# A change to a kernel

A Trainium2 kernel in Tile for eight cores. Each change is traced through the code before it is run; then its result is given, and at the end why.

## The inputs

From the reference program:

~~~python
D_MODEL = 4096
BATCH = 1
SEQ = 256
DEPTH = 1
CTX_LEN = 256
GRID_W = 64
EPS = 1e-6
MLA_HEADS = 12
MLA_NOPE = 128
MLA_ROPE = 64
MLA_V = 128
MLA_Q_RANK = 1024
MLA_KV_RANK = 512
MLA_WIDTH = MLA_HEADS * MLA_V
MLA_SCALE = (MLA_NOPE + MLA_ROPE) ** -0.5
ROPE_BASE = 10000.0
Q_BLOCK = 128
ML_HEADS = 8
ML_DQK = 96
ML_DV = 192
ML_WIDTH = ML_HEADS * ML_DV
ML_CHUNK = 64
POOL_WINDOWS = (2, 4, 8, 16)
POOL_GROUPS = 4
POOL_GC = 256
POOL_WIDTH = POOL_GROUPS * POOL_GC
MIX_WIDTH = MLA_WIDTH + ML_WIDTH + POOL_WIDTH
IN_SIZES = (MLA_Q_RANK, MLA_KV_RANK, MLA_ROPE,
            ML_HEADS * ML_DQK, ML_HEADS * ML_DQK, ML_WIDTH, ML_WIDTH,
            2 * ML_HEADS, 2 * ML_HEADS, POOL_WIDTH, MIX_WIDTH)
IN_OFFSETS = tuple(int(v) for v in np.cumsum(IN_SIZES)[:-1])
N_IN = int(sum(IN_SIZES))
kernel_name = "hybrid_mla_mlstm_pool_dit"
_drawn_inputs = setup_float32
def setup_float32(seed: int = 0) -> dict:
    key = jax.random.key(0)
    ks = jax.random.split(key, 19)
    D = D_MODEL
    def nrm(k, shape, s):
        return jax.random.normal(k, shape, jnp.float32) * s
    return {
        "x": nrm(ks[0], (BATCH, SEQ, D), 1.0),
        "c": nrm(ks[1], (BATCH, D), 1.0),
        "ctx": nrm(ks[2], (BATCH, CTX_LEN, D), 1.0),
        "c_ctx": nrm(ks[3], (D,), 1.0),
        "norm_w": 1.0 + nrm(ks[4], (DEPTH, D), 0.05),
        "w_mod": nrm(ks[5], (DEPTH, D, 3 * D), 0.5 * D ** -0.5),
        "b_mod": nrm(ks[6], (DEPTH, 3 * D), 0.02),
        "w_in": nrm(ks[7], (DEPTH, D, N_IN), D ** -0.5),
        "q_norm_w": 1.0 + nrm(ks[8], (DEPTH, MLA_Q_RANK), 0.05),
        "kv_norm_w": 1.0 + nrm(ks[9], (DEPTH, MLA_KV_RANK), 0.05),
        "w_uq": nrm(ks[10], (DEPTH, MLA_Q_RANK, MLA_HEADS * (MLA_NOPE + MLA_ROPE)), MLA_Q_RANK ** -0.5),
        "w_ukv": nrm(ks[11], (DEPTH, MLA_KV_RANK, MLA_HEADS * (MLA_NOPE + MLA_V)), MLA_KV_RANK ** -0.5),
        "ml_b_i": nrm(ks[12], (DEPTH, 2, ML_HEADS), 0.1),
        "ml_b_f": jnp.linspace(3.0, 6.0, ML_HEADS, dtype=jnp.float32) + nrm(ks[13], (DEPTH, 2, ML_HEADS), 0.1),
        "ml_norm_w": 1.0 + nrm(ks[14], (DEPTH, ML_WIDTH), 0.05),
        "pool_w": nrm(ks[15], (DEPTH, POOL_GROUPS, POOL_GC, POOL_GC), POOL_GC ** -0.5),
        "pool_scale": 1.0 + nrm(ks[16], (DEPTH, POOL_WIDTH), 0.05),
        "w_out": nrm(ks[17], (DEPTH, MIX_WIDTH, D), MIX_WIDTH ** -0.5),
        "final_norm_w": 1.0 + nrm(ks[18], (D,), 0.05),
    }
def setup_float32(seed=0):
    import zlib
    import numpy as np
    out = dict(_drawn_inputs(seed))
    spreads = {}
    factors = {'norm_w': 5.162,
     'b_mod': 5.139,
     'q_norm_w': 8.0,
     'kv_norm_w': 8.0,
     'w_uq': 6.1,
     'ml_b_i': 64.0,
     'ml_norm_w': 55.576,
     'pool_scale': 8.0}
    for name, (base, spread) in spreads.items():
        noise = np.random.default_rng([zlib.crc32(name.encode()), seed]).standard_normal(out[name].shape)
        drawn = base * np.exp(spread * noise) if base else spread * noise
        out[name] = jnp.asarray(drawn.astype(out[name].dtype))
    for name, factor in factors.items():
        out[name] = (out[name] * factor).astype(out[name].dtype)
    return out
def setup_inputs():
    return {k: jnp.asarray(v).astype(jnp.bfloat16) for k, v in setup_float32(0).items()}
~~~

## The kernel

This version passes the check below. Parts that the changes do not touch are left out, as marked.

~~~python
import numpy as np
import ml_dtypes
from concourse import mybir
import concourse.bass as bass
from concourse.libnrt import ArmIdentity
from concourse.replica_groups import get_dma_mask_from_physical
A = mybir.AluOpType
F = mybir.ActivationFunctionType
AX = mybir.AxisListType
PE = mybir.EngineType.PE
POOL = mybir.EngineType.Pool
BF = mybir.dt.bfloat16
F32 = mybir.dt.float32
GROUPS = [list(range(8))]
PA = {ArmIdentity(k, n=128).logical: ArmIdentity(k, n=128).pa for k in range(128)}
EPS = 1e-6
MLA_SCALE = 192 ** -0.5
O_CQ, O_CKV, O_KR, O_MQ, O_MK, O_MV, O_MO, O_G, O_PU, O_Z = (
    0, 1024, 1536, 1600, 2368, 3136, 4672, 6208, 6240, 7264)
def input_shard_spec():
    k4 = ("core_b", "hbm")
    e8 = ("core_b", "hbm", "core_a")
# ... lines 23 to 44 left out
    tf = np.zeros((8, 128, nf), np.float32)
# ... lines 46 to 71 left out
        tf[r, 0, o] = 1
# ... lines 73 to 81 left out
def kernel(tc, ins, outs):
    nc = tc.nc
    tb, tf = host_tables()
    tbd = nc.inline_tensor(tb, name="tbl_b")
    tfd = nc.inline_tensor(tf, name="tbl_f")
    pid = nc.sync.partition_id()
    q4 = nc.sync.snap(pid // 4)
    e512 = nc.sync.snap((pid % 4) * 1024 + (pid // 4) * 512)
    out = outs[0]
    w_in = ins["w_in"][0].rearrange("(t p) n -> p t n", p=128)
# ... lines 92 to 94 left out
    with ExitStack() as es:
        cp = es.enter_context(tc.sbuf_pool(name="cp", bufs=1))
        wr = es.enter_context(tc.sbuf_pool(name="wr", bufs=5))
        tq = es.enter_context(tc.sbuf_pool(name="tq", bufs=4))
        sp = es.enter_context(tc.sbuf_pool(name="sp", bufs=2))
        rp = es.enter_context(tc.sbuf_pool(name="rp", bufs=1))
# ... lines 101 to 103 left out
        def ring(shape, name):
            return wr.tile(shape, BF, name=name, tag="w")
        def tmp(shape, dt, name, tag="d"):
            return tq.tile(shape, dt, name=name, tag=tag, bufs={"d": 4, "b": 1, "c": 1, "p": 2, "n": 1, "k": 1}[tag])
        def mm_ps(name, dt=F32, n=512):
            return pm.tile([128, n], dt, name=name, tag="mm")
        def aux_ps(shape, name, dt=F32):
            return pa.tile(shape, dt, name=name, tag="aux")
        mh = cp.tile([128, 1], F32, name="mh")
        nc.gpsimd.memset(mh[:], -0.5)
        def rsq(v):
            nc.gpsimd.tensor_tensor(v, v, mh[:].to_broadcast([128, v.shape[1]]), op=A.pow)
        ecnt = [0]
        def evac(o, i):
            ecnt[0] += 1
            if ecnt[0] % 2:
                nc.vector.tensor_copy(o, i)
            else:
                nc.scalar.copy(o, i)
        cc_in = cp.tile([128, 2, 32], BF, name="cc_in")
        nc.scalar.dma_start(out=cc_in[:, 0, :], in_=ins["c"][0].rearrange("(p t) -> p t", p=128))
        nc.scalar.dma_start(out=cc_in[:, 1, :], in_=ins["c_ctx"][:].rearrange("(p t) -> p t", p=128))
        cb = cp.tile([128, 642], BF, name="cb")
        nc.sync.dma_start(out=cb[:], in_=tbd[bass.ds(pid, 1), :, :].rearrange("o p f -> (o p) f"))
        ident, amat, ones = cb[:, 0:128], cb[:, 128:640], cb[:, 640:641]
        xt = ring([128, 4, 1024], "xt")
        nc.sync.dma_start(out=xt[:, 0:2, :], in_=ins["ctx"][0].rearrange("(t p) n -> p t n", p=128))
        nc.sync.dma_start(out=xt[:, 2:4, :], in_=ins["x"][0].rearrange("(t p) n -> p t n", p=128))
        nw = cp.tile([128, 8], BF, name="nw")
        nc.scalar.dma_start(out=nw[:], in_=ins["norm_w"][0].rearrange("(t p) -> p t", p=128))
        bm = cp.tile([128, 3, 4], BF, name="bm")
        for s in range(3):
            nc.sync.dma_start(out=bm[:, s, :], in_=ins["b_mod"][0, bass.ds(e512 + s * 4096, 512)].rearrange("(t p) -> p t", p=128))
        wm = []
        for c in range(8):
            t = ring([128, 4, 1024], f"wm{c}")
            for s in range(2):
                nc.sync.dma_start(out=t[:, :, s * 512:(s + 1) * 512], in_=w_mod[:, 4 * c:4 * c + 4, bass.ds(e512 + s * 4096, 512)])
            wm.append(t)
        cf = cp.tile([128, tf.shape[2]], F32, name="cf")
        nc.sync.dma_start(out=cf[:], in_=tfd[bass.ds(pid, 1), :, :].rearrange("o p f -> (o p) f"))
        identf = cf[:, 0:128]
        invc = cf[:, 128:384]
        cosq, sinq = cf[:, 384:448], cf[:, 448:512]
        cosk, sink = cf[0:64, 512:576], cf[0:64, 576:640]
        i2 = cf[0:2, 640:642]
        seld = [cf[0:2, 642:770], cf[0:2, 770:898]]
        al, be, d0, d1 = (cf[0:2, 898 + i:899 + i] for i in range(4))
        qnw = cp.tile([128, 1], BF, name="qnw")
        nc.scalar.dma_start(out=qnw[:], in_=ins["q_norm_w"][0].unsqueeze(1))
        kvw = cp.tile([64, 512], BF, name="kvw")
        nc.scalar.dma_start(out=kvw[:], in_=ins["kv_norm_w"][0].partition_broadcast(64))
        bi = cp.tile([2, 1], BF, name="bi")
        nc.scalar.dma_start(out=bi[:], in_=ins["ml_b_i"][0])
        bfg = cp.tile([2, 1], BF, name="bfg")
        nc.scalar.dma_start(out=bfg[:], in_=ins["ml_b_f"][0])
        mnw = cp.tile([128, 192], BF, name="mnw")
        nc.scalar.dma_start(out=mnw[:], in_=ins["ml_norm_w"][0].partition_broadcast(128))
        pw = cp.tile([128, 2, 128], BF, name="pw")
        nc.scalar.dma_start(out=pw[:], in_=ins["pool_w"][0, 0].rearrange("(t p) n -> p t n", p=128))
        psc = cp.tile([128, 1], BF, name="psc")
        nc.scalar.dma_start(out=psc[:], in_=ins["pool_scale"][0].unsqueeze(1))
        fnw = cp.tile([128, 512], BF, name="fnw")
        nc.scalar.dma_start(out=fnw[:], in_=ins["final_norm_w"][:].partition_broadcast(128))
        sag = rp.tile([128, 8, 4], F32, name="sag")
        modr = rp.tile([128, 2, 16], F32, name="modr")
        ra1 = rp.tile([128, 2304], F32, name="ra1")
        rcq = rp.tile([128, 1024], F32, name="rcq")
        rb1 = rp.tile([128, 4608], BF, name="rb1")
        cqa = rp.tile([128, 8, 258], BF, name="cqa")
        rc1 = rp.tile([128, 4096], F32, name="rc1")
        agP = rp.tile([128, 8, 256], BF, name="agP")
        fss = rp.tile([128, 2, 8], F32, name="fss")
        def v3(t, lo, a, b, p=128):
            t = t[:] if t.dtype == BF else t[:].bitcast(BF)
            return t[0:p, lo:lo + a * b].rearrange("p (a b) -> p a b", a=a)
        r1a = v3(ra1, 0, 4, 1152, 64).bitcast(F32)
        agA = v3(ra1, 0, 8, 384)
        r1c = v3(rcq, 0, 4, 512).bitcast(F32)
        r6 = v3(rcq, 0, 4, 384)
        agk, agM = v3(rb1, 0, 8, 576), v3(rb1, 0, 8, 512, 96)
        r2 = v3(rc1, 0, 4, 1184).bitcast(F32)
        r3, r4 = v3(rc1, 4736, 4, 768), rp.tile([128, 4, 768], BF, name="r4")
        r4 = r4[:]
        r5 = rp.tile([128, 4, 768], BF, name="r5")
        fo = [v3(rc1, 0, 8, 512), v3(rc1, 4096, 8, 512)]
        shared = [sag, modr, ra1, rcq, rb1, cqa, rc1, r5, agP, fss]
        cc = es.enter_context(tc.collective(replica_groups=GROUPS, shared_outs=[s[:] for s in shared] + [r4], sems=19))
        semn = [0]
        def nsem():
            semn[0] += 1
            return cc.sems[semn[0] - 1]
        def bcast(dst, src, block=False, **kw):
            s = nsem()
            inc = cc.remote_dma_broadcast_einops(dst, src, remote_sem=s, **kw)
            cc.wait_inc(s, inc, acquire=[dst], block_collective=block)
        def quad(dst, src, acq):
            sem = nsem()
            for arm in tc.SwitchCoreId([POOL], n=128):
                rank = arm.logical % 8
                base = arm.logical - rank
                qd, me = rank // 4, rank % 4
                tr = []
                for j in range(4):
                    s = (me + j) % 4
                    peer = PA[base + qd * 4 + s]
                    tr.append(bass.RemoteDMATransfer(
                        dma_engine_mask=0xF << (4 * j), src=src(s),
                        dst=bass.Dst(dst(me), rid=peer.rid, pnc=peer.pnc, write_sem=sem.sem)))
                cc.remote_dma_fused(tr)
            cc.wait_inc(sem, 16, acquire=acq)
        ss = cp.tile([128, 4], F32, name="ss")
        hY = cp.tile([128, 8, 512], F32, name="hY")
# ... lines 217 to 220 left out
        rst = cp.tile([128, 4], F32, name="rst")
# ... lines 222 to 236 left out
        th = cp.tile([128, 2, 32], F32, name="th")
        csil = cp.tile([128, 32, 4], BF, name="csil")
# ... lines 239 to 243 left out
        mps = p1.tile([128, 8, 4], F32, name="mps", tag="mod")
# ... lines 245 to 248 left out
        mods = cp.tile([128, 8, 2], F32, name="mods")
# ... lines 250 to 254 left out
        sem = nsem()
        for arm in tc.SwitchCoreId([POOL], n=128):
# ... lines 257 to 264 left out
            cc.remote_dma_fused(tr)
        cc.wait_inc(sem, 16, acquire=[modr[:]])
        ma = cp.tile([128, 8, 2], F32, name="ma")
        mr4 = modr[:].rearrange("p q (b c) -> p q b c", c=2)
# ... lines 269 to 271 left out
        for k in range(8):
            ht = tmp([128, 512], F32, "ht")
            for c in range(2):
                tok = slice(256, 512) if c == 0 else slice(0, 256)
                sc, sh = ma[:, k, c:c + 1], mr4[:, k // 4, k % 4, c:c + 1]
                nc.vector.tensor_scalar(ht[:, tok], hY[:, k, tok], sc, sh, op0=A.mult, op1=A.add)
            nc.scalar.copy(hv[:, k, 0, :], ht[:])
            nc.vector.tensor_tensor(hv[:, k, 1, :], ht[:], hv[:, k, 0, :], op=A.subtract)
        def load_w(name, *segs):
            n = sum(s[1] for s in segs)
            t = ring([128, 8, n], name)
            o = 0
            for col, width in segs:
                nc.sync.dma_start(out=t[:, :, o:o + width], in_=w_in[:, :, col if isinstance(col, slice) else bass.ds(col, width)])
                o += width
            return t
        def proj_t(ps, w, c0, m, tok, ls=(0,)):
            for k in range(8):
                for l in ls:
                    nc.tensor.matmul(ps, lhsT=w[:, k, c0:c0 + m], rhs=hv[:, k, l, tok], start=(k == 0 and l == ls[0]), stop=(k == 7 and l == ls[-1]))
        def proj_n(ps, w, c0, n, tt, ls=(0,)):
            for k in range(8):
                for l in ls:
                    nc.tensor.matmul(ps, lhsT=hv[:, k, l, tt * 128:(tt + 1) * 128], rhs=w[:, k, c0:c0 + n], start=(k == 0 and l == ls[0]), stop=(k == 7 and l == ls[-1]))
        ALL, LAT = slice(0, 512), slice(256, 512)
        HL = (0, 1)
        w1 = load_w("w_ckv", (slice(O_CKV, O_KR + 64), 576))
        w1b = load_w("w_cq", (q4 * 512 + O_CQ, 512))
        w2b = ring([128, 8, 400], "w_mk")
        nc.sync.dma_start(out=w2b[:, :, 0:384], in_=w_in[:, :, bass.ds(q4 * 384 + O_MK, 384)])
        gst = cp.tile([128, 8, 32], BF, name="gst")
        nc.sync.dma_start(out=gst[:], in_=w_in[:, :, O_G:O_G + 32])
        w2 = load_w("w_mq", (q4 * 384 + O_MQ, 384))
        w3 = [load_w(f"w_mv{i}", (q4 * 768 + (O_MV + 384 * i), 384)) for i in range(2)]
        wuq = ring([128, 8, 576], "wuq")
        nc.sync.dma_start(out=wuq[:], in_=ins["w_uq"][0].rearrange("(t p) n -> p t n", p=128))
        wukv = ring([128, 4, 768], "wukv")
        nc.sync.dma_start(out=wukv[:], in_=ins["w_ukv"][0].rearrange("(t p) n -> p t n", p=128))
        w5 = load_w("w_pu", (q4 * 512 + O_PU, 512))
        w5b = load_w("w_zp", (q4 * 512 + (O_Z + 3072), 512))
        w6 = [load_w(f"w_za{i}", (q4 * 768 + (O_Z + 384 * i), 384)) for i in range(2)]
        w4 = [load_w(f"w_mo{i}", (q4 * 768 + (O_MO + 384 * i), 384)) for i in range(2)]
        w4b = [load_w(f"w_zm{i}", (q4 * 768 + (O_Z + 1536 + 384 * i), 384)) for i in range(2)]
        pidt = nc.tensor.partition_id()
        tb0 = nc.tensor.snap((pidt // 4) * 256)
        s1 = sp.tile([128, 2176], F32, name="s1", tag="s")
        s1a = s1[:, 0:1152].rearrange("p (t n) -> p t n", t=2)
        s1c = s1[:, 1152:2176].rearrange("p (s t) -> p s t", s=4)
        pk = [[mm_ps("ps") for _ in range(2)] for _ in range(2)]
        for k in range(8):
            for l in HL:
# ... lines 323 to 331 left out
            ps = mm_ps("ps")
# ... lines 333 to 336 left out
        s2 = sp.tile([128, 4, 592], F32, name="s2", tag="s")
# ... lines 338 to 345 left out
            ps = mm_ps("ps")
# ... lines 347 to 354 left out
        rk = cp.tile([64, 1], F32, name="rk")
# ... lines 356 to 373 left out
        m1 = cp.tile([128, 576], BF, name="m1")
# ... lines 375 to 382 left out
        qnf = cp.tile([128, 1], F32, name="qnf")
        nc.vector.tensor_copy(qnf[:], qnw[:])
        cqd = cp.tile([128, 2, 258], BF, name="cqd")
# ... lines 386 to 394 left out
        for arm in tc.SwitchCoreId([POOL], n=128):
# ... lines 396 to 403 left out
            cc.remote_dma_fused(tr)
        cc.wait_inc(semq, 16, acquire=[cqa[:]], block_collective=True)
        for t in range(2):
            ps = mm_ps("ps")
# ... lines 408 to 410 left out
        s3 = sp.tile([128, 4, 768], BF, name="s3", tag="s")
        for t in range(4):
            for i in range(2):
                ps = mm_ps("ps")
# ... lines 415 to 417 left out
        ssq = cp.tile([128, 1], F32, name="ssq")
# ... lines 419 to 424 left out
            ps = mm_ps("ps")
# ... lines 426 to 432 left out
        def hb(tab):
            return tab.rearrange("p (i d) -> p i d", i=2).unsqueeze(1).to_broadcast([128, 3, 2, 32])
# ... lines 435 to 448 left out
        vv = cp.tile([128, 4, 384], BF, name="vv")
        wkh = wukv[:].rearrange("p k (h d) -> p k h d", h=3)
        for h in range(3):
            ps = mm_ps("ps")
# ... lines 453 to 458 left out
        ah = tmp([128, 4, 512], BF, "ah", "b")
        nc.vector.tensor_copy(ah[:].rearrange("p k (r t) -> p r k t", r=8), agk[:, :, 0:512].rearrange("p r (k l t) -> p r k l t", k=4, l=2)[:, :, :, 0, :])
        for s in range(4):
            ps = mm_ps("ps")
# ... lines 463 to 466 left out
        qT = cp.tile([128, 3, 4, 128], BF, name="qT")
        for h in range(3):
            tp = aux_ps([128, 4, 128], "tq", BF)
            for i in range(4):
                nc.tensor.transpose(tp[:, i, :], qnat[:, h, i, :], ident)
            evac(qT[:, h], tp[:])
        pT = []
        for h in range(3):
            sps = aux_ps([128, 512], f"sps{h}")
            mmq = [(qT[:, h, 0, :], kT[:, h, 0, :]), (qT[:, h, 0, :], kT[:, h, 1, :]), (qT[:, h, 1, :], kT[:, h, 0, :]),
                   (qT[:, h, 2, :], agk[:, :, 512:576]), (qT[0:64, h, 3, :], agk[0:64, :, 512:576])]
            for i, (l, r) in enumerate(mmq):
                nc.tensor.matmul(sps[:], lhsT=l, rhs=r, start=(i == 0), stop=(i == 4))
            mx = cp.tile([128, 1], F32, name=f"mx{h}")
# ... lines 481 to 483 left out
            ls = cp.tile([128, 1], F32, name=f"ls{h}")
# ... lines 485 to 488 left out
            for s in range(4):
                nc.tensor.transpose(tp[:, s, :], pr[:, s * 128:(s + 1) * 128], ident)
            pt = cp.tile([128, 4, 128], BF, name=f"pT{h}")
            evac(pt[:], tp[:])
            pT.append(pt)
        aps = aux_ps([128, 3, 128], "aps")
        for h in range(3):
            for s in range(4):
                nc.tensor.matmul(aps[:, h, :], lhsT=vv[:, s, h * 128:(h + 1) * 128], rhs=pT[h][:, s, :], start=(s == 0), stop=(s == 3))
        aT = cp.tile([128, 384], BF, name="aT")
        nc.scalar.copy(aT[:], aps[:].rearrange("p a b -> p (a b)"))
        s5t = sp.tile([128, 2048], BF, name="s5", tag="s")
        s5 = s5t[:, 0:1024].rearrange("p (g f) -> p g f", g=2)
        s5z = s5t[:, 1024:2048].rearrange("p (s t) -> p s t", s=4)
        for t in range(2):
            ps = mm_ps("ps")
            proj_n(ps[:], w5, 0, 512, 2 + t)
            evac(s5[:, :, t * 256:(t + 1) * 256], ps[:].rearrange("p (g f) -> p g f", g=2))
        for h in range(2):
            ps = mm_ps("ps")
            for i in range(2):
                proj_t(ps[:, i * 256:(i + 1) * 256], w5b, (2 * h + i) * 128, 128, LAT)
            evac(s5z[:, 2 * h:2 * h + 2, :], ps[:].rearrange("p (s t) -> p s t", s=2))
        quad(lambda m: r5[:, m, 0:512], lambda s: s5[:, s // 2, :], [r5[:, :, 0:512]])
        quad(lambda m: r5[:, m, 512:768], lambda s: s5z[:, s, :], [r5[:, :, 512:768]])
        t2 = tmp([128, 2, 592], F32, "t2", "c")
        nc.vector.tensor_tensor(t2[:], r2[:, 0:2, :], r2[:, 2:4, :], op=A.add)
        mks = tmp([128, 592], F32, "mks")
        nc.vector.tensor_tensor(mks[:], t2[:, 0, :], t2[:, 1, :], op=A.add)
        gi = aux_ps([2, 512], "gi")
        gf = aux_ps([2, 512], "gf")
        for t in range(4):
            nc.tensor.matmul(gi[:, t * 128:(t + 1) * 128], lhsT=mks[:, t * 100 + 96:t * 100 + 98], rhs=identf, start=True, stop=True)
# ... lines 522 to 528 left out
        qk = cp.tile([96, 2, 768], BF, name="qk")
# ... lines 530 to 534 left out
        def row(name, nn=512):
            return cp.tile([2, nn], F32, name=name)
# ... lines 537 to 546 left out
        cst = cp.tile([2, 2], F32, name="cst")
# ... lines 548 to 553 left out
        gc = cp.tile([2, 1], F32, name="gc")
# ... lines 555 to 559 left out
        nc.vector.tensor_scalar(Gf, Gf, d0, None, op0=A.mult)
# ... lines 561 to 569 left out
        gcol = cp.tile([128, 6, 2], F32, name="gcol")
# ... lines 571 to 574 left out
        EP = hv[:, :, 1, :].rearrange("p (d s) t -> p d s t", d=2)
# ... lines 576 to 588 left out
        vx = cp.tile([128, 4, 193], BF, name="vx")
# ... lines 590 to 592 left out
        for sh in range(2):
# ... lines 594 to 598 left out
            for i in range(2):
                s = 2 * sh + i
                for d in range(2):
                    lo, hi = (0, 256) if s < 2 else ((128 * (s - 2), 256) if d == 0 else (0, 128 * (s - 1)))
                    nc.vector.scalar_tensor_tensor(out=Pp[:, d, s, lo:hi], in0=st[:, i, lo:hi], scalar=96 ** -0.5, in1=Ee[:, d, s, lo:hi], op0=A.mult, op1=A.mult)
        hsum = cp.tile([128, 2, 192], F32, name="hsum")
        for t in range(2):
            hp = aux_ps([128, 2, 193], f"hp{t}")
            for d in range(2):
                ss_ = [0, 1] + ([2, 3][:t + 1] if d == 0 else [2, 3][t:])
                for n, s in enumerate(ss_):
                    nc.tensor.matmul(hp[:, d, :], lhsT=Pp[:, d, s, t * 128:(t + 1) * 128], rhs=vx[:, s, :], start=(n == 0), stop=(n == len(ss_) - 1))
            den = cp.tile([128, 2], F32, name=f"den{t}")
# ... lines 612 to 616 left out
        hss = cp.tile([128, 2], F32, name="hss")
        hjk = tmp([128, 2, 192], F32, "hjk")
        for t in range(2):
            nc.scalar.activation(out=hjk[:, t, :], in_=hsum[:, t, :], func=F.Square, accum_out=hss[:, t:t + 1])
        nc.vector.tensor_scalar(hss[:], hss[:], 1.0 / 192, EPS, op0=A.mult, op1=A.add)
        rsq(hss[:])
        s6 = sp.tile([128, 2, 2, 384], BF, name="s6", tag="s")
        for i in range(2):
            for j in range(3):
                ps = mm_ps("ps")
                proj_t(ps[:, 0:256], w6[i], j * 128, 128, LAT)
                evac(s6[:, i, :, j * 128:(j + 1) * 128], ps[:, 0:256].rearrange("p (h t) -> p h t", h=2))
        quad(lambda m: r6[:, m, :], lambda s: s6[:, s // 2, s % 2, :], [r6])
        s4 = sp.tile([128, 4, 768], BF, name="s4", tag="s")
        for i in range(2):
            for wi, (w, o) in enumerate(((w4[i], 0), (w4b[i], 384))):
                for t in range(2):
                    ps = mm_ps("ps")
                    proj_n(ps[:, 0:384], w, 0, 384, 2 + t)
                    evac(s4[:, 2 * i:2 * i + 2, o + t * 192:o + (t + 1) * 192], ps[:, 0:384].rearrange("p (s f) -> p s f", s=2))
        quad(lambda m: r4[:, m, :], lambda s: s4[:, s, :], [r4])
        nc.vector.tensor_tensor(r5[:, 0:2, 0:512], r5[:, 0:2, 0:512], r5[:, 2:4, 0:512], op=A.add)
        uu = tmp([128, 512], BF, "uu")
        nc.vector.tensor_tensor(uu[:], r5[:, 0, 0:512], r5[:, 1, 0:512], op=A.add)
        pld = tmp([128, 2, 256], BF, "pld")
        for c in range(2):
            ps = mm_ps("ps")
            for t in range(2):
                nc.tensor.matmul(ps[:, 0:256], lhsT=uu[:, t * 256 + c * 128:t * 256 + (c + 1) * 128], rhs=amat[:, t * 256:(t + 1) * 256], start=(t == 0), stop=(t == 1))
            nc.vector.tensor_tensor(pld[:, c, :], ps[:, 0:256], invc, op=A.mult)
        yps = aux_ps([128, 256], "yps")
        for c in range(2):
            nc.tensor.matmul(yps[:], lhsT=pw[:, c, :], rhs=pld[:, c, :], start=(c == 0), stop=(c == 1))
        def half_silu(z, tag):
            tz = tmp(list(z.shape), BF, "tz" + tag)
            nc.scalar.activation(out=tz[:], in_=z, func=F.Tanh, scale=0.5)
            nc.vector.scalar_tensor_tensor(out=z, in0=tz[:], scalar=1.0, in1=z, op0=A.add, op1=A.mult)
        nc.vector.tensor_tensor(r5[:, 0:2, 512:768], r5[:, 0:2, 512:768], r5[:, 2:4, 512:768], op=A.add)
        zp = cp.tile([128, 256], BF, name="zp")
        nc.vector.tensor_tensor(zp[:], r5[:, 0, 512:768], r5[:, 1, 512:768], op=A.add)
        half_silu(zp[:], "p")
        psh = cp.tile([128, 1], F32, name="psh")
        nc.vector.tensor_scalar(psh[:], psc[:], 0.5, None, op0=A.mult)
        mixP = cp.tile([128, 256], BF, name="mixP")
        nc.vector.scalar_tensor_tensor(out=mixP[:], in0=yps[:], scalar=psh[:], in1=zp[:], op0=A.mult, op1=A.mult)
        bcast(agP[:], mixP[:], repeat="R p f -> S p R f")
        nc.vector.tensor_tensor(r6[:, 0:2, :], r6[:, 0:2, :], r6[:, 2:4, :], op=A.add)
        za = cp.tile([128, 384], BF, name="za")
        nc.vector.tensor_tensor(za[:], r6[:, 0, :], r6[:, 1, :], op=A.add)
        half_silu(za[:], "a")
        mixA = cp.tile([128, 384], BF, name="mixA")
        nc.vector.scalar_tensor_tensor(out=mixA[:], in0=aT[:], scalar=0.5, in1=za[:], op0=A.mult, op1=A.mult)
        bcast(agA, mixA[:], block=True, repeat="R p f -> S p R f")
        nc.vector.tensor_tensor(r4[:, 0:2, :], r4[:, 0:2, :], r4[:, 2:4, :], op=A.add)
        oz = tmp([128, 768], BF, "oz")
        nc.vector.tensor_tensor(oz[:], r4[:, 0, :], r4[:, 1, :], op=A.add)
        toz = tmp([128, 768], F32, "toz", "c")
        nc.scalar.activation(out=toz[:], in_=oz[:], func=F.Tanh, scale=0.5)
        gz = tmp([128, 384], F32, "gz")
        nc.vector.scalar_tensor_tensor(out=gz[:], in0=toz[:, 384:768], scalar=1.0, in1=oz[:, 384:768], op0=A.add, op1=A.mult)
# ... lines 677 to 679 left out
        ym = cp.tile([128, 384], BF, name="ym")
# ... lines 681 to 683 left out
        for a in range(2):
            for t in range(2):
                nc.tensor.transpose(ymp[:, a, t, :], ym[:, t * 192 + a * 96:t * 192 + (a + 1) * 96], ident)
        mixM = cp.tile([96, 512], BF, name="mixM")
        nc.scalar.copy(mixM[:], ymp[:].rearrange("p a t f -> p (a t f)"))
        bcast(agM, mixM[:], repeat="R p f -> S p R f")
        wo_p = ring([128, 8, 512], "wo_p")
        nc.sync.dma_start(out=wo_p[:], in_=w_out[3072:4096, :].rearrange("(t p) n -> p t n", p=128))
        wo_a = [ring([128, 6, 512], f"wo_a{i}") for i in range(2)]
        for i in range(2):
            nc.sync.dma_start(out=wo_a[i][:], in_=w_out[768 * i:768 * (i + 1), :].rearrange("(t p) n -> p t n", p=128))
        wo_m = [ring([96, 8, 512], f"wo_m{i}") for i in range(2)]
        for i in range(2):
            nc.sync.dma_start(out=wo_m[i][:], in_=w_out[1536 + 768 * i:1536 + 768 * (i + 1), :].rearrange("(t p) n -> p t n", p=96))
        gps = p1.tile([128, 4, 2], F32, name="gps", tag="mod")
# ... lines 699 to 705 left out
        gt = cp.tile([128, 4], F32, name="gt")
# ... lines 707 to 719 left out
        fs1 = cp.tile([128, 2], F32, name="fs1")
        frs = cp.tile([128, 2], F32, name="frs")
        ov = out[0].rearrange("(t p) (m q c) -> t p q m c", p=128, m=4, q=2)
        for t in range(2):
            ps = mm_ps("ps")
            mms = [(agP[:, R, t * 128:(t + 1) * 128], wo_p[:, R, :]) for R in range(8)]
            mms += [(agA[:, 2 * gg + t, j * 128:(j + 1) * 128], wo_a[gg // 2][:, 3 * (gg % 2) + j, :]) for gg in range(4) for j in range(3)]
            mms += [(agM[:, R, a * 256 + t * 128:a * 256 + (t + 1) * 128], wo_m[R // 4][:, 2 * (R % 4) + a, :]) for R in range(8) for a in range(2)]
            for i, (l, r) in enumerate(mms):
                nc.tensor.matmul(ps[:], lhsT=l, rhs=r, start=(i == 0), stop=(i == len(mms) - 1))
            nc.vector.tensor_tensor(oT[:, t, :], ps[:], gb, op=A.mult)
            nc.vector.tensor_tensor(oT[:, t, :], oT[:, t, :], xo[:, t, :], op=A.add)
            nc.scalar.activation(out=ofin[:, t, :], in_=oT[:, t, :], func=F.Square, accum_out=fs1[:, t:t + 1])
            bcast(fss[:, t, :], fs1[:, t:t + 1], repeat="R p f -> S p (R f)")
            nc.vector.tensor_reduce(out=frs[:, t:t + 1], in_=fss[:, t, :], axis=AX.X, op=A.add)
# ... lines 735 to 741 left out
~~~

## The check

Each version is built for the chip and then run in the instruction-level simulator with its race detector on. The run must end, and the outputs must be finite and agree with the reference within bounds. A version can fail by a data race, a semaphore race, a deadlock, NaN or inf, wrong values, a read of memory that it has not written, or a refusal by the build. The simulator fills memory that was never written with NaN and refuses most reads of bytes that still belong to an earlier tile. Tile gives a tile its slot at its first write; tiles of one tag take their slots in the order in which the code first writes them, while other ready work may be reordered; a deadlock over slots is found when the kernel is built.

## Change 1, to the kernel above

~~~diff
--- before.py
+++ after.py
@@ -123,48 +123,28 @@
         cc_in = cp.tile([128, 2, 32], BF, name="cc_in")
         nc.scalar.dma_start(out=cc_in[:, 0, :], in_=ins["c"][0].rearrange("(p t) -> p t", p=128))
         nc.scalar.dma_start(out=cc_in[:, 1, :], in_=ins["c_ctx"][:].rearrange("(p t) -> p t", p=128))
+        xt = ring([128, 4, 1024], "xt")
         cb = cp.tile([128, 642], BF, name="cb")
-        nc.sync.dma_start(out=cb[:], in_=tbd[bass.ds(pid, 1), :, :].rearrange("o p f -> (o p) f"))
-        ident, amat, ones = cb[:, 0:128], cb[:, 128:640], cb[:, 640:641]
-        xt = ring([128, 4, 1024], "xt")
-        nc.sync.dma_start(out=xt[:, 0:2, :], in_=ins["ctx"][0].rearrange("(t p) n -> p t n", p=128))
-        nc.sync.dma_start(out=xt[:, 2:4, :], in_=ins["x"][0].rearrange("(t p) n -> p t n", p=128))
         nw = cp.tile([128, 8], BF, name="nw")
-        nc.scalar.dma_start(out=nw[:], in_=ins["norm_w"][0].rearrange("(t p) -> p t", p=128))
         bm = cp.tile([128, 3, 4], BF, name="bm")
-        for s in range(3):
-            nc.sync.dma_start(out=bm[:, s, :], in_=ins["b_mod"][0, bass.ds(e512 + s * 4096, 512)].rearrange("(t p) -> p t", p=128))
         wm = []
         for c in range(8):
             t = ring([128, 4, 1024], f"wm{c}")
             for s in range(2):
                 nc.sync.dma_start(out=t[:, :, s * 512:(s + 1) * 512], in_=w_mod[:, 4 * c:4 * c + 4, bass.ds(e512 + s * 4096, 512)])
             wm.append(t)
-        cf = cp.tile([128, tf.shape[2]], F32, name="cf")
-        nc.sync.dma_start(out=cf[:], in_=tfd[bass.ds(pid, 1), :, :].rearrange("o p f -> (o p) f"))
-        identf = cf[:, 0:128]
-        invc = cf[:, 128:384]
-        cosq, sinq = cf[:, 384:448], cf[:, 448:512]
-        cosk, sink = cf[0:64, 512:576], cf[0:64, 576:640]
-        i2 = cf[0:2, 640:642]
-        seld = [cf[0:2, 642:770], cf[0:2, 770:898]]
-        al, be, d0, d1 = (cf[0:2, 898 + i:899 + i] for i in range(4))
-        qnw = cp.tile([128, 1], BF, name="qnw")
-        nc.scalar.dma_start(out=qnw[:], in_=ins["q_norm_w"][0].unsqueeze(1))
-        kvw = cp.tile([64, 512], BF, name="kvw")
-        nc.scalar.dma_start(out=kvw[:], in_=ins["kv_norm_w"][0].partition_broadcast(64))
-        bi = cp.tile([2, 1], BF, name="bi")
-        nc.scalar.dma_start(out=bi[:], in_=ins["ml_b_i"][0])
-        bfg = cp.tile([2, 1], BF, name="bfg")
-        nc.scalar.dma_start(out=bfg[:], in_=ins["ml_b_f"][0])
-        mnw = cp.tile([128, 192], BF, name="mnw")
-        nc.scalar.dma_start(out=mnw[:], in_=ins["ml_norm_w"][0].partition_broadcast(128))
-        pw = cp.tile([128, 2, 128], BF, name="pw")
-        nc.scalar.dma_start(out=pw[:], in_=ins["pool_w"][0, 0].rearrange("(t p) n -> p t n", p=128))
-        psc = cp.tile([128, 1], BF, name="psc")
-        nc.scalar.dma_start(out=psc[:], in_=ins["pool_scale"][0].unsqueeze(1))
-        fnw = cp.tile([128, 512], BF, name="fnw")
-        nc.scalar.dma_start(out=fnw[:], in_=ins["final_norm_w"][:].partition_broadcast(128))
+            if c == 0:
+                nc.sync.dma_start(out=xt[:, 0:2, :], in_=ins["ctx"][0].rearrange("(t p) n -> p t n", p=128))
+                nc.sync.dma_start(out=xt[:, 2:4, :], in_=ins["x"][0].rearrange("(t p) n -> p t n", p=128))
+                nc.sync.dma_start(out=cb[:], in_=tbd[bass.ds(pid, 1), :, :].rearrange("o p f -> (o p) f"))
+            if c == 1:
+                nc.sync.dma_start(out=nw[:], in_=ins["norm_w"][0].rearrange("(t p) -> p t", p=128))
+                for s in range(3):
+                    nc.sync.dma_start(out=bm[:, s, :], in_=ins["b_mod"][0, bass.ds(e512 + s * 4096, 512)].rearrange("(t p) -> p t", p=128))
+        ident, amat, ones = cb[:, 0:128], cb[:, 128:640], cb[:, 640:641]
+        idf = cp.tile([128, 128], F32, name="idf")
+        nc.vector.tensor_copy(idf[:], ident)
+        identf = idf[:]
         sag = rp.tile([128, 8, 4], F32, name="sag")
         modr = rp.tile([128, 2, 16], F32, name="modr")
         ra1 = rp.tile([128, 2304], F32, name="ra1")
@@ -274,7 +254,10 @@
             for c in range(2):
                 tok = slice(256, 512) if c == 0 else slice(0, 256)
                 sc, sh = ma[:, k, c:c + 1], mr4[:, k // 4, k % 4, c:c + 1]
-                nc.vector.tensor_scalar(ht[:, tok], hY[:, k, tok], sc, sh, op0=A.mult, op1=A.add)
+                if c:
+                    nc.vector.tensor_scalar(ht[:, tok], hY[:, k, tok], sc, sh, op0=A.mult, op1=A.add)
+                else:
+                    nc.scalar.activation(out=ht[:, tok], in_=hY[:, k, tok], func=F.Identity, scale=sc, bias=sh)
             nc.scalar.copy(hv[:, k, 0, :], ht[:])
             nc.vector.tensor_tensor(hv[:, k, 1, :], ht[:], hv[:, k, 0, :], op=A.subtract)
         def load_w(name, *segs):
@@ -296,22 +279,50 @@
         ALL, LAT = slice(0, 512), slice(256, 512)
         HL = (0, 1)
         w1 = load_w("w_ckv", (slice(O_CKV, O_KR + 64), 576))
-        w1b = load_w("w_cq", (q4 * 512 + O_CQ, 512))
+        w1b = ring([128, 8, 512], "w_cq")
+        nc.vector.tensor_copy(w1b[0:1, 0, 0:1], ma[0:1, 0, 0:1])
+        nc.sync.dma_start(out=w1b[:], in_=w_in[:, :, bass.ds(q4 * 512 + O_CQ, 512)])
         w2b = ring([128, 8, 400], "w_mk")
         nc.sync.dma_start(out=w2b[:, :, 0:384], in_=w_in[:, :, bass.ds(q4 * 384 + O_MK, 384)])
         gst = cp.tile([128, 8, 32], BF, name="gst")
         nc.sync.dma_start(out=gst[:], in_=w_in[:, :, O_G:O_G + 32])
         w2 = load_w("w_mq", (q4 * 384 + O_MQ, 384))
+        cf = cp.tile([128, tf.shape[2]], F32, name="cf")
+        nc.sync.dma_start(out=cf[:], in_=tfd[bass.ds(pid, 1), :, :].rearrange("o p f -> (o p) f"))
+        invc = cf[:, 128:384]
+        cosq, sinq = cf[:, 384:448], cf[:, 448:512]
+        cosk, sink = cf[0:64, 512:576], cf[0:64, 576:640]
+        i2 = cf[0:2, 640:642]
+        seld = [cf[0:2, 642:770], cf[0:2, 770:898]]
+        al, be, d0, d1 = (cf[0:2, 898 + i:899 + i] for i in range(4))
+        qnw = cp.tile([128, 1], BF, name="qnw")
+        nc.sync.dma_start(out=qnw[:], in_=ins["q_norm_w"][0].unsqueeze(1))
+        kvw = cp.tile([64, 512], BF, name="kvw")
+        nc.sync.dma_start(out=kvw[:], in_=ins["kv_norm_w"][0].partition_broadcast(64))
+        bi = cp.tile([2, 1], BF, name="bi")
+        nc.sync.dma_start(out=bi[:], in_=ins["ml_b_i"][0])
+        bfg = cp.tile([2, 1], BF, name="bfg")
+        nc.sync.dma_start(out=bfg[:], in_=ins["ml_b_f"][0])
+        mnw = cp.tile([128, 192], BF, name="mnw")
+        nc.sync.dma_start(out=mnw[:], in_=ins["ml_norm_w"][0].partition_broadcast(128))
+        pw = cp.tile([128, 2, 128], BF, name="pw")
+        nc.sync.dma_start(out=pw[:], in_=ins["pool_w"][0, 0].rearrange("(t p) n -> p t n", p=128))
+        psc = cp.tile([128, 1], BF, name="psc")
+        nc.sync.dma_start(out=psc[:], in_=ins["pool_scale"][0].unsqueeze(1))
+        fnw = cp.tile([128, 512], BF, name="fnw")
+        nc.sync.dma_start(out=fnw[:], in_=ins["final_norm_w"][:].partition_broadcast(128))
         w3 = [load_w(f"w_mv{i}", (q4 * 768 + (O_MV + 384 * i), 384)) for i in range(2)]
         wuq = ring([128, 8, 576], "wuq")
         nc.sync.dma_start(out=wuq[:], in_=ins["w_uq"][0].rearrange("(t p) n -> p t n", p=128))
         wukv = ring([128, 4, 768], "wukv")
         nc.sync.dma_start(out=wukv[:], in_=ins["w_ukv"][0].rearrange("(t p) n -> p t n", p=128))
+        w4, w4b = [], []
+        for i in range(2):
+            w4.append(load_w(f"w_mo{i}", (q4 * 768 + (O_MO + 384 * i), 384)))
+            w4b.append(load_w(f"w_zm{i}", (q4 * 768 + (O_Z + 1536 + 384 * i), 384)))
         w5 = load_w("w_pu", (q4 * 512 + O_PU, 512))
         w5b = load_w("w_zp", (q4 * 512 + (O_Z + 3072), 512))
         w6 = [load_w(f"w_za{i}", (q4 * 768 + (O_Z + 384 * i), 384)) for i in range(2)]
-        w4 = [load_w(f"w_mo{i}", (q4 * 768 + (O_MO + 384 * i), 384)) for i in range(2)]
-        w4b = [load_w(f"w_zm{i}", (q4 * 768 + (O_Z + 1536 + 384 * i), 384)) for i in range(2)]
         pidt = nc.tensor.partition_id()
         tb0 = nc.tensor.snap((pidt // 4) * 256)
         s1 = sp.tile([128, 2176], F32, name="s1", tag="s")
@@ -470,6 +481,14 @@
             for i in range(4):
                 nc.tensor.transpose(tp[:, i, :], qnat[:, h, i, :], ident)
             evac(qT[:, h], tp[:])
+        s4 = sp.tile([128, 4, 768], BF, name="s4", tag="s")
+        for i in range(2):
+            for wi, (w, o) in enumerate(((w4[i], 0), (w4b[i], 384))):
+                for t in range(2):
+                    ps = mm_ps("ps")
+                    proj_n(ps[:, 0:384], w, 0, 384, 2 + t)
+                    evac(s4[:, 2 * i:2 * i + 2, o + t * 192:o + (t + 1) * 192], ps[:, 0:384].rearrange("p (s f) -> p s f", s=2))
+        quad(lambda m: r4[:, m, :], lambda s: s4[:, s, :], [r4])
         pT = []
         for h in range(3):
             sps = aux_ps([128, 512], f"sps{h}")
@@ -491,26 +510,26 @@
             pt = cp.tile([128, 4, 128], BF, name=f"pT{h}")
             evac(pt[:], tp[:])
             pT.append(pt)
+        s5t = sp.tile([128, 2048], BF, name="s5", tag="s")
+        s5 = s5t[:, 0:1024].rearrange("p (g f) -> p g f", g=2)
+        s5z = s5t[:, 1024:2048].rearrange("p (s t) -> p s t", s=4)
+        for t in range(2):
+            ps = mm_ps("ps")
+            proj_n(ps[:], w5, 0, 512, 2 + t)
+            evac(s5[:, :, t * 256:(t + 1) * 256], ps[:].rearrange("p (g f) -> p g f", g=2))
+        for h in range(2):
+            ps = mm_ps("ps")
+            for i in range(2):
+                proj_t(ps[:, i * 256:(i + 1) * 256], w5b, (2 * h + i) * 128, 128, LAT)
+            evac(s5z[:, 2 * h:2 * h + 2, :], ps[:].rearrange("p (s t) -> p s t", s=2))
+        quad(lambda m: r5[:, m, 0:512], lambda s: s5[:, s // 2, :], [r5[:, :, 0:512]])
+        quad(lambda m: r5[:, m, 512:768], lambda s: s5z[:, s, :], [r5[:, :, 512:768]])
         aps = aux_ps([128, 3, 128], "aps")
         for h in range(3):
             for s in range(4):
                 nc.tensor.matmul(aps[:, h, :], lhsT=vv[:, s, h * 128:(h + 1) * 128], rhs=pT[h][:, s, :], start=(s == 0), stop=(s == 3))
         aT = cp.tile([128, 384], BF, name="aT")
         nc.scalar.copy(aT[:], aps[:].rearrange("p a b -> p (a b)"))
-        s5t = sp.tile([128, 2048], BF, name="s5", tag="s")
-        s5 = s5t[:, 0:1024].rearrange("p (g f) -> p g f", g=2)
-        s5z = s5t[:, 1024:2048].rearrange("p (s t) -> p s t", s=4)
-        for t in range(2):
-            ps = mm_ps("ps")
-            proj_n(ps[:], w5, 0, 512, 2 + t)
-            evac(s5[:, :, t * 256:(t + 1) * 256], ps[:].rearrange("p (g f) -> p g f", g=2))
-        for h in range(2):
-            ps = mm_ps("ps")
-            for i in range(2):
-                proj_t(ps[:, i * 256:(i + 1) * 256], w5b, (2 * h + i) * 128, 128, LAT)
-            evac(s5z[:, 2 * h:2 * h + 2, :], ps[:].rearrange("p (s t) -> p s t", s=2))
-        quad(lambda m: r5[:, m, 0:512], lambda s: s5[:, s // 2, :], [r5[:, :, 0:512]])
-        quad(lambda m: r5[:, m, 512:768], lambda s: s5z[:, s, :], [r5[:, :, 512:768]])
         t2 = tmp([128, 2, 592], F32, "t2", "c")
         nc.vector.tensor_tensor(t2[:], r2[:, 0:2, :], r2[:, 2:4, :], op=A.add)
         mks = tmp([128, 592], F32, "mks")
@@ -620,53 +639,10 @@
             nc.scalar.activation(out=hjk[:, t, :], in_=hsum[:, t, :], func=F.Square, accum_out=hss[:, t:t + 1])
         nc.vector.tensor_scalar(hss[:], hss[:], 1.0 / 192, EPS, op0=A.mult, op1=A.add)
         rsq(hss[:])
-        s6 = sp.tile([128, 2, 2, 384], BF, name="s6", tag="s")
-        for i in range(2):
-            for j in range(3):
-                ps = mm_ps("ps")
-                proj_t(ps[:, 0:256], w6[i], j * 128, 128, LAT)
-                evac(s6[:, i, :, j * 128:(j + 1) * 128], ps[:, 0:256].rearrange("p (h t) -> p h t", h=2))
-        quad(lambda m: r6[:, m, :], lambda s: s6[:, s // 2, s % 2, :], [r6])
-        s4 = sp.tile([128, 4, 768], BF, name="s4", tag="s")
-        for i in range(2):
-            for wi, (w, o) in enumerate(((w4[i], 0), (w4b[i], 384))):
-                for t in range(2):
-                    ps = mm_ps("ps")
-                    proj_n(ps[:, 0:384], w, 0, 384, 2 + t)
-                    evac(s4[:, 2 * i:2 * i + 2, o + t * 192:o + (t + 1) * 192], ps[:, 0:384].rearrange("p (s f) -> p s f", s=2))
-        quad(lambda m: r4[:, m, :], lambda s: s4[:, s, :], [r4])
-        nc.vector.tensor_tensor(r5[:, 0:2, 0:512], r5[:, 0:2, 0:512], r5[:, 2:4, 0:512], op=A.add)
-        uu = tmp([128, 512], BF, "uu")
-        nc.vector.tensor_tensor(uu[:], r5[:, 0, 0:512], r5[:, 1, 0:512], op=A.add)
-        pld = tmp([128, 2, 256], BF, "pld")
-        for c in range(2):
-            ps = mm_ps("ps")
-            for t in range(2):
-                nc.tensor.matmul(ps[:, 0:256], lhsT=uu[:, t * 256 + c * 128:t * 256 + (c + 1) * 128], rhs=amat[:, t * 256:(t + 1) * 256], start=(t == 0), stop=(t == 1))
-            nc.vector.tensor_tensor(pld[:, c, :], ps[:, 0:256], invc, op=A.mult)
-        yps = aux_ps([128, 256], "yps")
-        for c in range(2):
-            nc.tensor.matmul(yps[:], lhsT=pw[:, c, :], rhs=pld[:, c, :], start=(c == 0), stop=(c == 1))
         def half_silu(z, tag):
             tz = tmp(list(z.shape), BF, "tz" + tag)
             nc.scalar.activation(out=tz[:], in_=z, func=F.Tanh, scale=0.5)
             nc.vector.scalar_tensor_tensor(out=z, in0=tz[:], scalar=1.0, in1=z, op0=A.add, op1=A.mult)
-        nc.vector.tensor_tensor(r5[:, 0:2, 512:768], r5[:, 0:2, 512:768], r5[:, 2:4, 512:768], op=A.add)
-        zp = cp.tile([128, 256], BF, name="zp")
-        nc.vector.tensor_tensor(zp[:], r5[:, 0, 512:768], r5[:, 1, 512:768], op=A.add)
-        half_silu(zp[:], "p")
-        psh = cp.tile([128, 1], F32, name="psh")
-        nc.vector.tensor_scalar(psh[:], psc[:], 0.5, None, op0=A.mult)
-        mixP = cp.tile([128, 256], BF, name="mixP")
-        nc.vector.scalar_tensor_tensor(out=mixP[:], in0=yps[:], scalar=psh[:], in1=zp[:], op0=A.mult, op1=A.mult)
-        bcast(agP[:], mixP[:], repeat="R p f -> S p R f")
-        nc.vector.tensor_tensor(r6[:, 0:2, :], r6[:, 0:2, :], r6[:, 2:4, :], op=A.add)
-        za = cp.tile([128, 384], BF, name="za")
-        nc.vector.tensor_tensor(za[:], r6[:, 0, :], r6[:, 1, :], op=A.add)
-        half_silu(za[:], "a")
-        mixA = cp.tile([128, 384], BF, name="mixA")
-        nc.vector.scalar_tensor_tensor(out=mixA[:], in0=aT[:], scalar=0.5, in1=za[:], op0=A.mult, op1=A.mult)
-        bcast(agA, mixA[:], block=True, repeat="R p f -> S p R f")
         nc.vector.tensor_tensor(r4[:, 0:2, :], r4[:, 0:2, :], r4[:, 2:4, :], op=A.add)
         oz = tmp([128, 768], BF, "oz")
         nc.vector.tensor_tensor(oz[:], r4[:, 0, :], r4[:, 1, :], op=A.add)
@@ -687,6 +663,41 @@
         mixM = cp.tile([96, 512], BF, name="mixM")
         nc.scalar.copy(mixM[:], ymp[:].rearrange("p a t f -> p (a t f)"))
         bcast(agM, mixM[:], repeat="R p f -> S p R f")
+        s6 = sp.tile([128, 2, 2, 384], BF, name="s6", tag="s")
+        for i in range(2):
+            for j in range(3):
+                ps = mm_ps("ps")
+                proj_t(ps[:, 0:256], w6[i], j * 128, 128, LAT)
+                evac(s6[:, i, :, j * 128:(j + 1) * 128], ps[:, 0:256].rearrange("p (h t) -> p h t", h=2))
+        quad(lambda m: r6[:, m, :], lambda s: s6[:, s // 2, s % 2, :], [r6])
+        nc.vector.tensor_tensor(r6[:, 0:2, :], r6[:, 0:2, :], r6[:, 2:4, :], op=A.add)
+        za = cp.tile([128, 384], BF, name="za")
+        nc.vector.tensor_tensor(za[:], r6[:, 0, :], r6[:, 1, :], op=A.add)
+        half_silu(za[:], "a")
+        mixA = cp.tile([128, 384], BF, name="mixA")
+        nc.vector.scalar_tensor_tensor(out=mixA[:], in0=aT[:], scalar=0.5, in1=za[:], op0=A.mult, op1=A.mult)
+        bcast(agA, mixA[:], block=True, repeat="R p f -> S p R f")
+        nc.vector.tensor_tensor(r5[:, 0:2, 0:512], r5[:, 0:2, 0:512], r5[:, 2:4, 0:512], op=A.add)
+        uu = tmp([128, 512], BF, "uu")
+        nc.vector.tensor_tensor(uu[:], r5[:, 0, 0:512], r5[:, 1, 0:512], op=A.add)
+        pld = tmp([128, 2, 256], BF, "pld")
+        for c in range(2):
+            ps = mm_ps("ps")
+            for t in range(2):
+                nc.tensor.matmul(ps[:, 0:256], lhsT=uu[:, t * 256 + c * 128:t * 256 + (c + 1) * 128], rhs=amat[:, t * 256:(t + 1) * 256], start=(t == 0), stop=(t == 1))
+            nc.vector.tensor_tensor(pld[:, c, :], ps[:, 0:256], invc, op=A.mult)
+        yps = aux_ps([128, 256], "yps")
+        for c in range(2):
+            nc.tensor.matmul(yps[:], lhsT=pw[:, c, :], rhs=pld[:, c, :], start=(c == 0), stop=(c == 1))
+        nc.vector.tensor_tensor(r5[:, 0:2, 512:768], r5[:, 0:2, 512:768], r5[:, 2:4, 512:768], op=A.add)
+        zp = cp.tile([128, 256], BF, name="zp")
+        nc.vector.tensor_tensor(zp[:], r5[:, 0, 512:768], r5[:, 1, 512:768], op=A.add)
+        half_silu(zp[:], "p")
+        psh = cp.tile([128, 1], F32, name="psh")
+        nc.vector.tensor_scalar(psh[:], psc[:], 0.5, None, op0=A.mult)
+        mixP = cp.tile([128, 256], BF, name="mixP")
+        nc.vector.scalar_tensor_tensor(out=mixP[:], in0=yps[:], scalar=psh[:], in1=zp[:], op0=A.mult, op1=A.mult)
+        bcast(agP[:], mixP[:], repeat="R p f -> S p R f")
         wo_p = ring([128, 8, 512], "wo_p")
         nc.sync.dma_start(out=wo_p[:], in_=w_out[3072:4096, :].rearrange("(t p) n -> p t n", p=128))
         wo_a = [ring([128, 6, 512], f"wo_a{i}") for i in range(2)]
@@ -722,9 +733,9 @@
         ov = out[0].rearrange("(t p) (m q c) -> t p q m c", p=128, m=4, q=2)
         for t in range(2):
             ps = mm_ps("ps")
-            mms = [(agP[:, R, t * 128:(t + 1) * 128], wo_p[:, R, :]) for R in range(8)]
+            mms = [(agM[:, R, a * 256 + t * 128:a * 256 + (t + 1) * 128], wo_m[R // 4][:, 2 * (R % 4) + a, :]) for R in range(8) for a in range(2)]
             mms += [(agA[:, 2 * gg + t, j * 128:(j + 1) * 128], wo_a[gg // 2][:, 3 * (gg % 2) + j, :]) for gg in range(4) for j in range(3)]
-            mms += [(agM[:, R, a * 256 + t * 128:a * 256 + (t + 1) * 128], wo_m[R // 4][:, 2 * (R % 4) + a, :]) for R in range(8) for a in range(2)]
+            mms += [(agP[:, R, t * 128:(t + 1) * 128], wo_p[:, R, :]) for R in range(8)]
             for i, (l, r) in enumerate(mms):
                 nc.tensor.matmul(ps[:], lhsT=l, rhs=r, start=(i == 0), stop=(i == len(mms) - 1))
             nc.vector.tensor_tensor(oT[:, t, :], ps[:], gb, op=A.mult)
~~~

### Trace

1. Hunk by hunk.
 - Hunk 1: `xt`, `cb`, `nw`, `bm` keep their `tile()` calls, but their loads move inside the `wm` loop. `cf` and the small constants leave this place, and `identf` becomes a copy of `ident` in the new tile `idf`.
 - Hunk 2: the `ht` half for c == 0 moves to ScalarE with `F.Identity`.
 - Hunk 3: `w1b` gets a one-element VectorE write before its load. `cf` and the constants load later on the sync queue. The `w4`/`w4b` loads move ahead of `w5`, `w5b`, `w6` in tag "w".
 - Hunk 4: the `s4` block and its `quad` into `r4` move ahead of the attention scores.
 - Hunk 5: the `s5` block moves ahead of `aps`.
 - Hunks 6 and 7: `s6`, the A branch and the P branch move behind `bcast(agM, ...)`.
 - Hunk 8: the order of the final matmul terms is reversed.

2. Hunk 1: who writes the constants before their first read? `cb` is loaded in trip c == 0, and `idf` is written by `nc.vector.tensor_copy(idf[:], ident)` afterwards. An identity of 0 and 1 is exact in bf16, so `identf` keeps its values provided `cb[:, 0:128]` holds the identity, as its use as the transpose identity shows. `nw` and `bm` are loaded in trip c == 1. The readers of `invc`, `cosq`, `seld`, `d0` in the printed lines come after the new `cf` load. Lines 217 to 254 are partly left out and are not guessed at.

3. Ring "w", 5 slots, by first write: wm0, xt, wm1, wm2, wm3 fill the slots; wm4, wm5, wm6, wm7, w1 and w1b each take a slot that xt or an earlier wm tile gives up. All of those are modulation and input data that are consumed without w1b. The extra write `nc.vector.tensor_copy(w1b[0:1, 0, 0:1], ma[0:1, 0, 0:1])` needs `ma`, which needs `modr`. That exchange goes out on Pool and needs no later sync load in the printed lines. The load then overwrites the element, ordered as a write after a write. No cycle appears.

4. Later ring trips: w2b, w2, w3a, w3b, wuq, wukv, mo0, zm0, mo1, zm1, w5, w5b, w6a, w6b. mo0 takes the slot of w2, zm0 of w3a, mo1 of w3b, zm1 of wuq, w5 of wukv. The consumers run in the order wuq, wukv, the `s4` block, the `s5` block, the `s6` block. Each slot's holder is read before the consumer of its successor. Then w6a, w6b, wo_p, wo_a0, wo_a1 hold the ring, and wo_m0, wo_m1 take the two w6 slots after `s6`. The old order of `w4` behind `w6` would have jammed against the new consumers, and the reordered loads match them.

5. Hunk 2: is the ScalarE form legal? `scale=sc` and `bias=sh` are [128, 1] F32 columns of SBUF, and the Trainium skill's ScalarE page gives func(scale * in + bias) with per-partition pointers. The two halves of `ht` are disjoint, and both are written before `nc.scalar.copy(hv[:, k, 0, :], ht[:])`. Values stay within rounding.

6. Tag "s", 2 slots: s1, s2, s3, s4, s5, s6. s4 takes the slot of s2, s5 of s3, s6 of s4. Each predecessor is a send source whose exchange was issued earlier. The largest tile is s2 at 4 * 592 * 4 = 9472 bytes, unchanged. The PSUM evacuations still use `mm_ps`, with one tile live at a time in these blocks.

7. Do the moved quads land in memory still in use at a peer? `r4` and `r5` are their own `rp` tiles, with no alias printed. `r6` is a view of `rcq` shared with `r1c`. Its send moves later, and the `cqa` wait with `block_collective=True` still comes first. These destinations raise no new overlap.

8. Now `agM`. The line `agk, agM = v3(rb1, 0, 8, 576), v3(rb1, 0, 8, 512, 96)` puts both in `rb1`: agk spans elements 0 to 4607, agM 0 to 4095 on partitions 0 to 95. In the printed lines the readers of `agk` are the copy into `ah` and the score matmuls with `agk[:, :, 512:576]` and `agk[0:64, :, 512:576]`. `bcast(agM, mixM[:], ...)` writes this region on all eight cores. What tells core 0 that core 7 has finished its scores?

9. In the version before, the preceding broadcast was `bcast(agA, mixA[:], block=True, ...)`. `mixA` reads `aT`, which is made from `aps`, which reads `pT`, which comes from the scores. So a core's contribution to agA proves that its agk reads are over. The blocking wait counted all ranks and held back the next collective, which was agM. After the change agM is issued first, and that blocking wait stands behind it.

10. Does another chain replace it? `mixM` comes from `ym`, which needs `r4`, `r2`, `r3` and local mLSTM work. The `r4` contributions come from `s4`, now computed from `hv` and `w4`, ahead of the scores in the code, and they come from four cores only. Core 0 thus hears nothing from cores 4 to 7 by this path, and even cores 1 to 3 can send `s4` before reading `agk` in their scores. The `r5` quads do not need scores as data, and their waits have `block_collective` False by absence and do not feed `mixM`. The `cqa` block precedes the scores.

11. Could core 0's own order help? Its PE work puts its own scores ahead of its `ymp`, but that orders only its own `rb1`. Core 7's reads are on core 7, and core 0's remote write carries a semaphore that core 7 waits on only before reading agM. `acquire=[dst]` sits on that receive wait. The printed lines show no signal from the receiver back to the sender that would guard the second use of `rb1`. Nothing therefore orders core 0's DMA write into core 7's `rb1` against core 7's score matmuls.

12. Remaining places. `agA` overlays `ra1`, whose `r1a` readers precede the `cqa` and agk traffic, and its send is later than before. `fo` overlays `r2` and `r3` in `rc1`; lines 735 to 741 are left out, but `frs` needs `fss` from all ranks, so a use after it has an all-core order. In hunk 8 the sum keeps start at i == 0 and stop at the last, so only the rounding order changes. The semaphore count is unchanged, since the exchanges are only moved.

13. Weighing: the ring, the slots, the operands and the constants close. The one fault followed to the end is the remote write of agM over agk at a peer with no ordering edge. It exists whatever the timing, although a builder guard inside the collective could still cover it. The forecast is a data race on `rb1`.

Verdict before the run: it fails with a data race (chance of passing: 17 in 100).

### Result

The version failed with a data race.

~~~text
concourse.bass_interp.WorkerRaceCondition: Worker process crashed during simulation: 1 (exit code 1), 2 (exit code 1), 3 (exit code 1), 4 (exit code 1)
Worker 1 raised bass_rust.RaceCondition: Multi-core race on rb1_166: prior op issued by core 0, current op issued by core 7 (detected on core 0)
WRITE(rb1_166) without proper synchronization with prior op READ(rb1_166) which is core 0 DVE instruction #68, but this WRITE is only synchronized with core 0 DVE instructions through #63.
Prior Instruction I-1868 : DVE TensorCopy wait:S[DMAHOSTGEN1_88]>=32 out=[dt.bfloat16@ah_1867_set:[[2048, 128], [64, 8], [512, 4], [1, 64]]] in=[dt.bfloat16@rb1_166_set:[[4608, 128], [576, 8], [128, 4], [1, 64]]]  update:S[DVE_88]++1 layer=timed_kernel
Current Instruction I-2694 :  PL RemoteDMABroadcastHostgenTriggerAnt wait:S[Activation_88]>=85 out=[dt.bfloat16@rb1_166_set:[[4608, 96], [1, 4096]]] in=[dt.bfloat16@mixM_2692_set:[[512, 96], [1, 512]]] contiguous_bytes=1024 remote_sem=112 remote_sem_name=collective_11_88 local_sem_update=SyncUpdate(sync_type='semaphore', id=120, ant_name='DMAHOSTGEN0_88', update_mode='sem-add-imm', update_value=16, update_reg=None) src_stride_d=0 src_stride_i=262144 src_stride_j=0 dst_stride_s=1024 dst_stride_i=262144 dst_stride_j=0 dim_i=96 dim_j=1 dst_shared=False cce=0 cce_dtype=0 replica_group_size=8 port_ [cut]
Prior Instruction Traceback:
File "kernel.py", line 471, in kernel
nc.vector.tensor_copy(ah[:].rearrange("p k (r t) -> p r k t", r=8), agk[:, :, 0:512].rearrange("p r (k l t) -> p r k l t", k=4, l=2)[:, :, :, 0, :])
Current Instruction Traceback:
File "kernel.py", line 665, in kernel
bcast(agM, mixM[:], repeat="R p f -> S p R f")
File "kernel.py", line 178, in bcast
inc = c
~~~

## Trying a fix

Steps 8 to 11 found it: core 7's `bcast(agM, ...)` (I-2694) writes `rb1_166` over core 0's `ah` copy of `agk`, DVE #68, synchronized only through #63. The send must again follow the blocking `agA` wait, to which every core contributes after its `agk` reads.

~~~diff
--- before.py
+++ after.py
@@ -663,5 +663,4 @@
         mixM = cp.tile([96, 512], BF, name="mixM")
         nc.scalar.copy(mixM[:], ymp[:].rearrange("p a t f -> p (a t f)"))
-        bcast(agM, mixM[:], repeat="R p f -> S p R f")
         s6 = sp.tile([128, 2, 2, 384], BF, name="s6", tag="s")
         for i in range(2):
@@ -678,4 +677,5 @@
         nc.vector.scalar_tensor_tensor(out=mixA[:], in0=aT[:], scalar=0.5, in1=za[:], op0=A.mult, op1=A.mult)
         bcast(agA, mixA[:], block=True, repeat="R p f -> S p R f")
+        bcast(agM, mixM[:], repeat="R p f -> S p R f")
         nc.vector.tensor_tensor(r5[:, 0:2, 0:512], r5[:, 0:2, 0:512], r5[:, 2:4, 0:512], op=A.add)
         uu = tmp([128, 512], BF, "uu")
~~~

Each `mixA` descends through `aT`, `aps` and `pT` or `vv` from its core's `agk` reads, so the blocking count of 16 orders them all before any `agM` send. Tiles, slot order and the number of semaphores stay as built; `mixM` is still computed early. `agP` still follows and has its own tile. The remaining risk is a second race hidden by the first, likely only around left-out uses of `rc1` or the early `r4` exchange. Chance of passing: 84 in 100.

The patched version passed the check.

The run confirms that sending agM behind the blocking agA wait removes the race and that no second fault was hidden; the patched version was not run on a chip. It cures the fault but orders more than the `agk` reads need: the agM send now also waits for `s6`, its `quad` and the rest of the A branch, so its early overlap is given up. The early `mixM` stays. A separate tile for agM could keep the early send; its space was not counted.

## Why change 1 failed

A remote write into reused memory needs a signal from each receiver that its old reads are over, and the sender must be held for it. By default `cc.wait_inc` executes nothing; with `block_collective=True` it runs as a Pool wait that holds this collective's later sends. Before the change the agA wait, counting all ranks, did this for agM, since each `mixA` descends from its core's `agk` reads.

The message shows no wrong bytes, and core 7's write follows long work that core 0's copy does not need; overtaking is not run. On a chip this likely does no harm in practice, but no signal rules it out.

The trace in hindsight. The forecast was right, by the right cause. Steps 8 to 11 decided it. Recounted: 8 * 576 = 4608 and 8 * 512 = 4096 elements; s2 takes 4 * 592 * 4 = 9472 bytes. The message names the `ah` copy, one of the readers in step 8, on core 0 with core 7 writing, the mirror of that step's example. The doubt in step 13, "a builder guard inside the collective could still cover it", was a guess, and the result settles that none did. Steps 2, 4 and 12 rested partly on left-out lines. So do steps 8 and 9 and the fix: what the `ah` copy feeds stands in the left-out lines 463 to 466, so its part of the chain to `mixA` is inferred, and lines 453 to 458 may hold further `agk` reads. The patched version passed with the rest of the change in place.

To carry over. When remote sends into reused buffers are reordered, check for each destination which wait, a blocking one or one that the sent data depends on, proved that every receiver had finished its old reads, and whether that wait still stands before the send.
